# A change to a kernel

A Trainium2 kernel in raw Bass. Each change is traced through the code before it is run; then its result is given, and at the end why.

## The inputs

From the reference program:

~~~python
D_MODEL = 1024
BATCH = 1
SEQ = 512
DEPTH = 2
N_MIXERS = 2
N_A = (DEPTH + N_MIXERS - 1) // N_MIXERS
N_B = DEPTH // N_MIXERS
RWKV_HEAD = 64
RWKV_HEADS = D_MODEL // RWKV_HEAD
D_DECAY_LORA = max(32, int(round(1.8 * D_MODEL ** 0.5 / 32)) * 32)
D_AAA_LORA = max(32, int(round(1.8 * D_MODEL ** 0.5 / 32)) * 32)
D_MV_LORA = max(32, int(round(1.3 * D_MODEL ** 0.5 / 32)) * 32)
D_GATE_LORA = max(32, int(round(0.6 * D_MODEL ** 0.8 / 32)) * 32)
GN_EPS = RWKV_HEAD * 1e-5
ATT_HEADS = 16
ATT_HEAD_DIM = D_MODEL // ATT_HEADS
KV_LATENT = 128
IDX_HEADS = 8
IDX_DIM = 64
TOPK_MAX = 256
TOPK_DIV = 4
Q_BLOCK = 128
DSA_PROJ = ATT_HEADS * ATT_HEAD_DIM + KV_LATENT + IDX_HEADS * IDX_DIM + IDX_DIM + IDX_HEADS
REL_BUCKETS = 32
REL_MAX_DIST = 128
FFN_HIDDEN = -(-8 * D_MODEL // (3 * 256)) * 256
DEEPNORM_ALPHA = (2 * DEPTH) ** 0.25
DEEPNORM_BETA = (8 * DEPTH) ** -0.25
LN_EPS = 1e-5
DEPTH_2 = 1
D_CONV = D_MODEL // 2
CONV_WIDTH = 31
M_INNER = D_MODEL // 2
def setup_inputs(seed=0):
    out = dict(first_inputs(seed))
    for name, value in second_inputs(seed + 1).items():
        if name != "x":
            out[name + "_2"] = value
    return out
def setup_inputs(seed=0):
    import zlib
    import numpy as np
    out = dict(_drawn_inputs(seed))
    spreads = {}
    factors = {'rwkv_w1': 8.0,
     'rwkv_w2': 8.0,
     'rwkv_a1': 4.34,
     'rwkv_a2': 4.394,
     'rwkv_k_k': 8.0,
     'rwkv_k_a': 5.073,
     'rwkv_lnx_g': 8.0,
     'rwkv_lnx_b': 7.549,
     'dsa_kv_norm': 8.0,
     'b_ada_2': 3.035,
     'g_norm1_2': 8.0,
     'conv_dw_b_2': 8.0,
     'conv_ln_g_2': 8.0,
     'conv_ln_b_2': 8.0,
     'qk_conv_b_2': 8.0,
     'm_norm_g_2': 8.0,
     'g_norm2_2': 4.995,
     'b_rg_2': 8.0,
     'b_re_2': 7.502,
     'g_final_2': 2.756}
    for name, (base, spread) in spreads.items():
        noise = np.random.default_rng([zlib.crc32(name.encode()), seed]).standard_normal(out[name].shape)
        drawn = base * np.exp(spread * noise) if base else spread * noise
        out[name] = __import__('jax').numpy.asarray(drawn.astype(out[name].dtype))
    for name, factor in factors.items():
        out[name] = (out[name] * factor).astype(out[name].dtype)
    return out
~~~

## The kernel

This version passes the check below. Parts that the changes do not touch are left out, as marked.

~~~python
import math
from contextlib import ExitStack
import concourse.bass as bass
import numpy as np
from concourse import mybir
from concourse.alu_op_type import AluOpType as ALU
F32 = mybir.dt.float32
I32 = mybir.dt.int32
U32 = mybir.dt.uint32
F32R = mybir.dt.float32r
ACT = mybir.ActivationFunctionType
AX = mybir.AxisListType
P = 128
D = 1024
T = 512
KD = D // P
NT = T // P
HALF = 512
# ... lines 19 to 23 left out
def chain(engine, sem):
    count = [0]
    def link(ins):
        count[0] += 1
        ins.then_inc(sem, 1)
        engine.wait_ge(sem, count[0])
    return link
# ... lines 31 to 36 left out
class Room:
# ... lines 38 to 41 left out
    def sb(self, name, shape, dt=F32):
        return self.ctx.enter_context(self.nc.sbuf_tensor(f"{self.phase}_{name}", shape, dt))
    def shared(self, *tiles):
        out = []
        for name, shape, dt in tiles[:-1]:
# ... lines 47 to 49 left out
    def ps(self, name, shape):
        return self.ctx.enter_context(self.nc.psum_tensor(f"{self.phase}_{name}", shape, F32))
    def sem(self, name):
        sem = self.nc.alloc_semaphore(f"{self.phase}_{name}")
        self.sems.append(sem)
        return sem
# ... lines 56 to 70 left out
        room = Room(nc, ctx, "mod")
# ... lines 72 to 86 left out
        copied = room.sem("copied")
# ... lines 88 to 147 left out
def swiglu(nc, phase, x_in, mod, w_in, w_out, ln_g, ln_b, ident_dram, x_out, next_cond, next_w, next_b, next_mod):
    PAIRS = NF // 2
    PIECES = NF + 2
    PIECE = 6 * D // PIECES
    shift, scale, gate = (mod[n * D:(n + 1) * D] for n in (3, 4, 5))
    with ExitStack() as ctx:
        room = Room(nc, ctx, phase)
# ... lines 155 to 164 left out
        ident = room.sb("ident", [P, P])
# ... lines 166 to 180 left out
        bank = [room.ps(f"bank{i}", [P, HALF]) for i in range(8)]
# ... lines 182 to 195 left out
        with nc.Block() as block:
# ... lines 197 to 324 left out
            def _(dve):
# ... lines 326 to 345 left out
                def gate_up(n, h):
                    f = bass.ds(n, 1)
                    both, high, low = (v[:, f, :].rearrange("p a t -> p (a t)") for v in (hid, act_high, act_low))
# ... lines 349 to 397 left out
def deepnorm_rows(nc, dve, link, bank_of, y_psum, x, gt, y, st, mv, rstd, var_done, root, scaled):
    for t in range(NT):
        for j in range(NH2):
            cols = slice(j * HALF, (j + 1) * HALF)
# ... lines 402 to 418 left out
HEADS = 16
HD = D // HEADS
CHUNK = 64
NC = T // CHUNK
GN_EPS = HD * 1e-5
DECAY_SCALE = -math.exp(-0.5)
def rwkv_project(nc, room, buf, x_in, mod, w, ident_dram):
    AR, BT, KT, V, G, PC, BON = (buf[n] for n in ("AR", "BT", "KT", "V", "G", "PC", "BON"))
# ... lines 427 to 439 left out
    ident = room.sb("ident", [P, P])
# ... lines 441 to 462 left out
    bank = [room.ps(f"bank{i}", [P, HALF]) for i in range(8)]
# ... lines 464 to 480 left out
    steps = room.sem("steps")
# ... lines 482 to 495 left out
    with nc.Block() as block:
# ... lines 497 to 523 left out
        def _(pe):
# ... lines 525 to 548 left out
            for n, (name, q) in enumerate(jobs):
# ... lines 550 to 561 left out
                elif name in ("R", "K"):
                    s = 2 if name == "R" else 3
                    half = 2 * (s - 2) + q // 4
                    slot = (half + 1) % 2
# ... lines 566 to 570 left out
                elif name == "V":
                    half = 4 + q // 4
                    slot = (half + 1) % 2
# ... lines 574 to 578 left out
                elif name == "Hg":
                    pe.wait_ge(ring_loaded[1], 16 * 3 + 16 * 3)
                    rows = P if q == 0 else R_G2
# ... lines 582 to 603 left out
        def _(act):
# ... lines 605 to 631 left out
            for q in range(KD):
                nc.scalar.copy(V[:, q % 4, (q // 4) * HALF:(q // 4 + 1) * HALF], arrived("V", q)[:, :]).then_inc(act_took, 1)
            for q in range(2):
                rows = P if q == 0 else R_G2
                nc.scalar.activation(hid[0:rows, q, :], arrived("Hg", q)[0:rows, :], ACT.Sigmoid).then_inc(act_took, 1)
            for q in range(KD):
                nc.scalar.copy(G[:, q % 4, (q // 4) * HALF:(q // 4 + 1) * HALF], arrived("G", q)[:, :]).then_inc(act_took, 1)
            act.wait_ge(bonus_psum, KD)
            nc.scalar.copy(BON[:, :, :].rearrange("p t h -> p (t h)"), bank[6][:, 0:NT * HEADS]).then_inc(root_done, 1)
        @block.vector
        def _(dve):
            link = chain(dve, steps)
            link(nc.vector.memset(resets[:, :], 1.0))
            nc.vector.memset(resets[:, 0:T:CHUNK], 0.0).then_inc(consts, 1)
            link(nc.vector.memset(same_head[:, :], 0.0))
            link(nc.vector.memset(same_head[0:HD, 0:HD], 1.0))
            nc.vector.memset(same_head[HD:P, HD:P], 1.0).then_inc(consts, 1)
            link(nc.vector.memset(head_of[:, :], 0.0))
            link(nc.vector.memset(head_of[0:HD, 0:1], 1.0))
            nc.vector.memset(head_of[HD:P, 1:2], 1.0).then_inc(consts, 1)
# ... lines 652 to 672 left out
            for q in range(KD):
# ... lines 674 to 676 left out
                nc.vector.tensor_tensor(AR[:, q, 0, :], KT[:, q, :], BT[:, q, :], ALU.subtract).then_inc(logs_done, 1)
            dve.wait_ge(act_took, 2 + 2 * KD)
            for q in range(KD):
                dve.wait_ge(exps_done, q + 1)
                link(nc.vector.tensor_scalar(KT[:, q, :], V_a[:, q, :], vec[:, KA, q:q + 1], vec[:, KA1, q:q + 1], ALU.mult, ALU.add))
                link(nc.vector.tensor_tensor(KT[:, q, :], KT[:, q, :], BT[:, q, :], ALU.mult))
                nc.vector.tensor_tensor(BT[:, q, :], BT[:, q, :], V_a[:, q, :], ALU.mult).then_inc(rates_used, 1)
            dve.wait_ge(rates_used, KD)
            for q in range(KD):
                link(nc.vector.tensor_copy(PC[:, q, :], AR[:, q, 1, CHUNK - 1:T:CHUNK]))
                dve.wait_ge(job_done, number[("R", q)] + 1)
                nc.vector.tensor_tensor(AR[:, q, 1, :], AR[:, q, 1, :], bank[number[("R", q)] % 4][:, :], ALU.mult).then_inc(dve_took, 1)
            mix(4, 2)
            def directions(q):
# ... lines 691 to 695 left out
                link(nc.vector.tensor_tensor(BT[:, q, :], BT[:, q, :], kk[:, s, :], ALU.mult))
                link(nc.vector.scalar_tensor_tensor(out=AR[:, q, 0, :], in0=kk[:, s, :], scalar=-1.0, in1=AR[:, q, 0, :],
                                                    op0=ALU.mult, op1=ALU.mult))
            for q in range(KD):
# ... lines 700 to 704 left out
                link(nc.vector.tensor_tensor(KT[:, q, :], KT[:, q, :], bank[n % 4][:, :], ALU.mult))
                nc.vector.tensor_tensor(sq[:, q % 2, :], kk[:, q % 2, :], kk[:, q % 2, :], ALU.mult).then_inc(sq_done, 1)
                dve.wait_ge(sq_done, q + 1)
                nc.vector.memset(resets[:, 0:1], 0.0).then_inc(dve_took, 1)
            mix(5, 5)
            directions(KD - 2)
            directions(KD - 1)
            dve.wait_ge(dve_took, 2 * KD)
            for q in range(KD):
                if q >= 2:
                    dve.wait_ge(bonus_psum, q - 1)
                link(nc.vector.scalar_tensor_tensor(out=sq[:, q % 2, :], in0=AR[:, q, 1, :], scalar=vec[:, RK, q:q + 1], in1=KT[:, q, :],
                                                    op0=ALU.mult, op1=ALU.mult))
                nc.vector.memset(kk[:, 0, 0:1], 0.0).then_inc(rk_done, 1)
def rwkv_buffers(room):
    return {
        "AR": room.sb("AR", [P, KD, 2, T]), "BT": room.sb("BT", [P, KD, T]), "KT": room.sb("KT", [P, KD, T]),
        "V": room.sb("V", [P, NT, D]), "G": room.sb("G", [P, NT, D]), "PC": room.sb("PC", [P, KD, NC]),
# ... lines 723 to 1011 stand in the diff
    x = buf["BT"][:, :, :].rearrange("p (t a) n -> p t (a n)", t=NT)
    oT = buf["KT"][:, :, :]
    y = room.sb("y", [P, NT, D])
    gt = room.sb("gt", [P, D])
    g = room.sb("g", [P, D])
    b = room.sb("b", [P, D])
    lnx_g = room.sb("lnx_g", [P, D])
    lnx_b = room.sb("lnx_b", [P, D])
    ident = room.sb("ident", [P, P])
    mean = room.sb("mean", [P, NT, HEADS])
    var = room.sb("var", [P, NT, HEADS])
    st = room.sb("st", [P, NT, 2, 6])
    mv = room.sb("mv", [P, NT, 2])
    rstd = room.sb("rstd", [P, NT])
    bank = [room.ps(f"bank{i}", [P, HALF]) for i in range(8)]
    loaded = room.sem("loaded")
# ... lines 1028 to 1032 left out
    steps = room.sem("steps")
# ... lines 1034 to 1038 left out
    y_psum = room.sem("y_psum")
# ... lines 1040 to 1045 left out
    H = lambda v: v.rearrange("p (h i) -> p h i", h=HEADS)
    wide = lambda v: v.rearrange("p (h a) -> p h a", a=1).broadcast_to([P, HEADS, HD])
    with nc.Block() as block:
        @block.sync
        def _(sp):
            sp.dma_start(ident[:, :], ident_dram).then_inc(ident_loaded, 16)
# ... lines 1052 to 1057 left out
            sp.dma_start(x, x_in.rearrange("(t p) d -> p t d", p=P)).then_inc(loaded, 16)
# ... lines 1059 to 1063 left out
        def _(pool):
            for t in range(NT):
                nc.gpsimd.tensor_tensor(H(V[:, t, :]), H(V[:, t, :]), wide(BON[:, t, :]), ALU.mult).then_inc(bonus_done, 1)
            affine_rows(nc, pool, y, g, b, (v_loaded, 16 * 3), scaled, g_done, normed)
        @block.tensor
        def _(pe):
            pe.wait_ge(ident_loaded, 16)
            for t in range(NT):
# ... lines 1072 to 1082 left out
                for j in range(NH2):
# ... lines 1084 to 1086 left out
                    last.then_inc(y_psum, 1)
        @block.scalar
        def _(act):
            for t in range(NT):
                act.wait_ge(gn_var, t + 1)
                nc.scalar.activation(var[:, t, :], var[:, t, :], ACT.Sqrt).then_inc(gn_root, 1)
                for j in range(2):
                    act.wait_ge(oT_psum, 2 * t + j + 1)
                    nc.scalar.copy(oT[:, 4 * j:4 * j + 4, t * P:(t + 1) * P], bank[6 + j][:, :].rearrange("p (n t) -> p n t", n=4)).then_inc(oT_done, 1)
# ... lines 1096 to 1126 left out
def rwkv(nc, x_in, mod, w, ln_g, ln_b, ident_dram, masks_dram, x_out):
    with ExitStack() as ctx:
# ... lines 1129 to 1131 left out
        Y = Room(nc, ctx, "rwkv").sb("Y", [P, NT, D])
# ... lines 1133 to 1136 left out
LATENT = 128
IDX_HEADS = 8
IDX_DIM = 64
# ... lines 1140 to 1156 left out
def dsa(nc, x_in, mod, w, ln_g, ln_b, ident_dram, buckets_dram, causal_dram, rows_dram, skew_dram, x_out):
# ... lines 1158 to 1162 left out
    NK = [P * (t + 1) for t in range(NT)]
    OFF = [sum(NK[:t]) for t in range(NT)]
    SEEN = sum(NK)
    with ExitStack() as ctx:
        room = Room(nc, ctx, "dsa")
# ... lines 1168 to 1188 left out
        L = room.sb("L", [P, 2, SEEN])
# ... lines 1190 to 1193 left out
        ident = room.sb("ident", [P, P])
# ... lines 1195 to 1207 left out
        bank = [room.ps(f"bank{i}", [P, HALF]) for i in range(8)]
# ... lines 1209 to 1219 left out
        with nc.Block() as block:
# ... lines 1221 to 1264 left out
            def _(pe):
# ... lines 1266 to 1275 left out
                def project(name, q):
# ... lines 1277 to 1279 left out
                    for k in range(KD):
                        if name == "tok":
                            pe.wait_ge(s["tok_loaded"], 32)
                            out, lhs, rhs = bank[n % 4][:, 0:LATENT + IDX_HEADS], hT[:, k, q * P:(q + 1) * P], w_tok[:, k, :]
                        elif name == "kidx":
                            pe.wait_ge(s["kidx_loaded"], 32)
                            out, lhs, rhs = bank[n % 4][:, :], w_kidx[:, k, :, :].rearrange("p a i -> p (a i)"), hT[:, k, :]
                        elif name == "qidx":
                            pe.wait_ge(ring_loaded[0], 16)
                            out, lhs, rhs = bank[n % 4][:, :], ring(0)[:, k, q * P:(q + 1) * P], hT[:, k, :]
                        else:
                            slot = 1 - q // 4
                            pe.wait_ge(ring_loaded[slot], 16 if slot else 32)
                            out, lhs, rhs = bank[n % 4][:, :], ring(slot)[:, k, (q % 4) * P:(q % 4 + 1) * P], hT[:, k, :]
# ... lines 1294 to 1304 left out
                for t in range(1, NT):
                    for i in range(IDX_HEADS):
                        rows = slice(IDX_DIM * (i % 2), IDX_DIM * (i % 2 + 1))
# ... lines 1308 to 1345 left out
                def query_latents(h):
                    q, rows = h // 2, slice(HD * (h % 2), HD * (h % 2 + 1))
# ... lines 1348 to 1519 left out
M_HEADS = 4
M_INNER = D // 2
M_DIM = M_INNER // M_HEADS
CQ = D_CONV // P
RMS_EPS = 1e-6
def hybrid(nc, x_in, mod, w, ident_dram, upto_dram, pick_dram, x_out):
# ... lines 1526 to 1528 left out
    with ExitStack() as ctx:
        room = Room(nc, ctx, "hyb")
# ... lines 1531 to 1547 left out
        KOFF = [ks * T - P * (ks * (ks - 1) // 2) for ks in range(NT)]
# ... lines 1549 to 1555 left out
        cols = room.sb("cols", [P, 2, NT, M_HEADS])
# ... lines 1557 to 1561 left out
        ident = room.sb("ident", [P, P])
# ... lines 1563 to 1571 left out
        bank = [room.ps(f"bank{i}", [P, HALF]) for i in range(8)]
# ... lines 1573 to 1943 left out
    return np.repeat(np.eye(M_HEADS, dtype=np.float32)[:, :, None], P, axis=2)
# ... lines 1945 to 1950 left out
PICKS = 2
D_EXP = D // 2
EF = D_EXP // P
# ... lines 1954 to 1968 left out
    return np.repeat(row[None].astype(np.float32), P, axis=0)
# ... lines 1970 to 1978 left out
        loaded = {name: [keep.sem(f"{name}_loaded{i}") for i in range(2)] for name in raw}
# ... lines 1980 to 1997 left out
    add = room.sb("add", [P, D])
    gn = room.sb("gn", [P, D])
    ssq = room.sb("ssq", [P, NT])
    ident = room.sb("ident", [P, P])
    earlier = room.sb("earlier", [P, P])
    ones = room.sb("ones", [P, P])
    numbers = room.sb("numbers", [P, PICKS, NT, 2], I32)
    slot = room.sb("slot", [P, PICKS, NT], I32)
# ... lines 2006 to 2026 left out
    before = room.sb("before", [1, UNITS, EXPERTS])
    u_exp = room.sb("u_exp", [1, 3, UNITS])
    bank = [room.ps(f"bank{i}", [P, HALF]) for i in range(8)]
# ... lines 2030 to 2196 left out
    ident = room.sb("ident", [P, P])
    p_x = room.ps("p_x", [P, 2, HALF])
# ... lines 2199 to 2363 left out
            def halves(n, name, high_half, low, both):
                nc.vector.tensor_copy(high_half, both).then_inc(s[f"{name}_high"], 1)
                dve.wait_ge(s[f"{name}_high"], n + 1)
                low_half(nc.vector, low, both, high_half).then_inc(s[f"{name}_split"], 1)
# ... lines 2368 to 2465 left out
    def inside(name, shape, dt=F32):
        return nc.dram_tensor(name, shape, dt, kind="Internal").ap()
    def first(*names):
        return {n.split(":")[0]: a[n.split(":")[-1]][0] for n in names}
    ident = a["ident"]
# ... lines 2471 to 2499 left out
    arrays.update(ident=np.eye(P, dtype=np.float32), masks=chunk_masks(), buckets=distance_buckets(), causal=causal_block(),
                  upto=upto_block(), picks=head_picks(), earlier=earlier_block(), numbers=token_rows(), empty=empty_slots(), desc=descending())
# ... lines 2502 to 2508 left out
~~~

## The check

Each version is built for the chip and then run in the instruction-level simulator with its race detector on. The run must end, and the outputs must be finite and agree with the reference within bounds. A version can fail by a data race, a semaphore race, a deadlock, NaN or inf, wrong values, a read of memory that it has not written, or a refusal by the build. The simulator fills memory that was never written with NaN and refuses most reads of bytes that still belong to an earlier tile.

## Change 1, to the kernel above

~~~diff
--- before.py
+++ after.py
@@ -723,289 +723,269 @@
         "BON": room.sb("BON", [P, NT, HEADS]),
     }
 LEVELS = 6
-M_STRICT, M_UPTO, M_FIRST = LEVELS, LEVELS + 1, LEVELS + 2
+M_FIRST, M_FIRST_T, M_STRICT, M_UPTO, M_EYE = range(LEVELS - 1, LEVELS + 4)
 def chunk_masks():
-    i = np.arange(P)
-    early, late = i[:, None], i[None, :]
+    i = np.arange(CHUNK)
+    late, early = i[:, None], i[None, :]
     kinds = []
     for n in range(LEVELS):
         b = 1 << n
         kinds.append((early // (2 * b) == late // (2 * b)) & (late // b % 2 == 1) & (early // b % 2 == 0))
-    same = early // CHUNK == late // CHUNK
-    kinds += [same & (early < late), same & (early <= late), kinds[0].T]
-    return np.stack(kinds, axis=1).astype(np.float32)
+    kinds = kinds[1:] + [kinds[0], kinds[0].T, late < early, late <= early, late == early]
+    return np.tile(np.stack(kinds, axis=1).astype(np.float32), (2, 1, 1))
 def rwkv_chunks(nc, room, buf, Y, ident_dram, masks_dram):
     AR, BT, KT, V, PC = (buf[n] for n in ("AR", "BT", "KT", "V", "PC"))
-    GH = 4
-    def slot(q, e):
-        return q // 2 * GH + e * 2 + q % 2
-    def by_parity(v):
-        return v.rearrange("p (q e i) -> p q e i", q=KD, e=2)
-    masks = room.sb("masks", [P, LEVELS + 3, P])
+    HQ = KD // 2
+    def halves(v):
+        return v.rearrange("p (q e i) -> p e q i", e=2, i=HD)
+    def head(q, e):
+        return slice((2 * q + e) * HD, (2 * q + e + 1) * HD)
+    masks = room.sb("masks", [P, LEVELS + 4, CHUNK])
     ident = room.sb("ident", [P, P])
-    RB = room.sb("RB", [P, HEADS, P])
-    MK = room.sb("MK", [P, HEADS, 2, P])
-    XT = room.sb("XT", [P, HEADS, P])
-    X = room.sb("X", [P, 2, GH, P])
-    LT = room.sb("LT", [P, 2, GH, P])
-    LTm = room.sb("LTm", [P, 2, 2, GH, P])
-    W = room.sb("W", [P, 2, GH, P])
-    tok = [room.sb(n, [P, D]) for n in ("Btok", "Ktok")]
-    Z = room.sb("Z", [P, D])
-    U = room.sb("U", [P, D])
+    LT = room.sb("LT", [P, 2, KD, CHUNK])
+    MK = room.sb("MK", [P, 2, KD, 2, CHUNK])
+    RBB = room.sb("RBB", [P, 2, KD, 2, CHUNK])
+    ZA = room.sb("ZA", [P, 2, KD, 2, CHUNK])
+    UT = room.sb("UT", [P, 2, KD, 2, CHUNK])
+    Ktok = room.sb("Ktok", [P, D])
+    X = room.sb("X", [P, 2, KD, CHUNK])
+    XT = room.sb("XT", [P, 2, KD, CHUNK])
+    W = room.sb("W", [P, 2, KD, CHUNK])
     S = room.sb("S", [P, 2, KD, HD])
-    pB = room.ps("pB", [P, 2, HALF])
-    pK = room.ps("pK", [P, 2, HALF])
-    pL = room.ps("pL", [P, HALF])
-    p5 = room.ps("p5", [P, HALF])
-    pT = room.ps("pT", [P, 2, HALF])
-    p_w = [pB[:, 0, :], pK[:, 1, :]]
-    p_x = [pB[:, 1, :], pL[:, :]]
-    p_xt = [pK[:, 0, :], p5[:, :]]
-    loaded = room.sem("loaded")
-    s_zeroed = room.sem("s_zeroed")
-    tok_psum = room.sem("tok_psum")
-    tok_done = room.sem("tok_done")
-    b_psum = room.sem("b_psum")
-    k_psum = room.sem("k_psum")
-    l_psum = room.sem("l_psum")
-    lt_done = room.sem("lt_done")
-    prod_taken = room.sem("prod_taken")
-    x_first = room.sem("x_first")
-    ltm_done = room.sem("ltm_done")
-    w_psum = room.sem("w_psum")
-    w_done = room.sem("w_done")
-    x_psum = room.sem("x_psum")
-    x_done = room.sem("x_done")
-    z_psum = room.sem("z_psum")
-    z_done = [room.sem(f"z_done{i}") for i in range(2)]
-    u_psum = room.sem("u_psum")
-    u_done = [room.sem(f"u_done{i}") for i in range(2)]
-    s_psum = room.sem("s_psum")
-    s_done = room.sem("s_done")
-    y_psum = room.sem("y_psum")
-    y_done = room.sem("y_done")
-    steps = room.sem("steps")
-    def many(m, n=GH):
-        return m.rearrange("p (a t) -> p a t", a=1).broadcast_to([P, n, P])
-    def heads(p):
-        return p.rearrange("p (a t) -> p a t", a=GH)
-    def level_steps():
-        n = 0
-        for t in range(NT):
-            for gp in range(2):
-                for level in range(1, LEVELS):
-                    for sub in range(2):
-                        yield n, t, gp, level, sub
-                        n += 1
-    def first_step(t, gp):
-        return (t * 2 + gp) * (LEVELS - 1) * 2
+    pA, pB, pC, pD = (room.ps(n, [P, 2, HALF]) for n in ("pA", "pB", "pC", "pD"))
+    names = """loaded s_zeroed tr_psum tr_done l_psum x0_done b_psum lt_done rb_done k_psum mk_done w_psum w_done x_psum x_done
+               z_psum z_done ut_psum ut_done rg_psum rg_done gs_psum s_done y_psum y_done steps"""
+    s = {n: room.sem(n) for n in names.split()}
+    p_b = [pA, pD]
+    p_k = [pB, pC]
+    def mask(n, *shape):
+        return masks[:, n, :].rearrange("p (a b t) -> p a b t", a=1, b=1).broadcast_to([P, *shape, CHUNK])
+    def of_half(v, a):
+        return v[:, :, a * HQ:(a + 1) * HQ]
+    def pairs(p):
+        return p[:, :, :].rearrange("p e (q k t) -> p e q k t", k=2, t=CHUNK)
+    def quarter(p, a):
+        return p[:, a, :].rearrange("p (e q t) -> p e q t", e=2, t=CHUNK)
+    def turn(t, level, a):
+        return (t * (LEVELS - 1) + level - 1) * 2 + a
+    own = [slice(0, CHUNK), slice(CHUNK, P)]
     with nc.Block() as block:
         @block.sync
         def _(sp):
-            sp.dma_start(ident[:, :], ident_dram).then_inc(loaded, 16)
-            sp.dma_start(masks[:, :, :], masks_dram).then_inc(loaded, 16)
+            sp.dma_start(ident[:, :], ident_dram).then_inc(s["loaded"], 16)
+            sp.dma_start(masks[:, :, :], masks_dram).then_inc(s["loaded"], 16)
         @block.gpsimd
         def _(pool):
-            nc.gpsimd.memset(S[:, 0, :, :], 0.0).then_inc(s_zeroed, 1)
-            nc.gpsimd.memset(Z[:, :], 0.0).then_inc(s_zeroed, 1)
-            nc.gpsimd.memset(U[:, :], 0.0).then_inc(s_zeroed, 1)
-            pool.wait_ge(loaded, 32)
-            for n, t, gp, level, sub in level_steps():
-                pool.wait_ge(lt_done, (t * 2 + gp) * 2 + sub + 1)
-                if n >= 4:
-                    pool.wait_ge(w_psum, n - 3)
-                nc.gpsimd.tensor_tensor(LTm[:, sub, level % 2, :, :], LT[:, sub, :, :], many(masks[:, level, :]), ALU.mult).then_inc(ltm_done, 1)
+            nc.gpsimd.memset(S[:, 0, :, :], 0.0).then_inc(s["s_zeroed"], 1)
         @block.tensor
         def _(pe):
-            pe.wait_ge(loaded, 32)
+            def matmul(out, lhs, rhs, start=True, stop=True):
+                return nc.tensor.matmul(out, lhs, rhs, start=start, stop=stop, skip_group_check=True)
+            def transposes(t, src, into):
+                toks = slice(t * P, (t + 1) * P)
+                for q in range(KD):
+                    last = nc.tensor.transpose(into[:, q // 4, (q % 4) * P:(q % 4 + 1) * P], src(q, toks), ident[:, :])
+                last.then_inc(s["tr_psum"], 1)
+            def now(t, cc):
+                return slice(t * P + cc * CHUNK, t * P + (cc + 1) * CHUNK)
+            def products(t, a, src, p):
+                for q in range(a * HQ, (a + 1) * HQ):
+                    for cc in range(2):
+                        for e in range(2):
+                            out = p[own[cc], e, (q % HQ) * 2 * CHUNK:(q % HQ + 1) * 2 * CHUNK]
+                            last = matmul(out, src[own[e], q, now(t, cc)], AR[own[e], q, :, now(t, cc)])
+                return last
+            def passing(t):
+                for q in range(KD):
+                    for cc in range(2):
+                        for e in range(2):
+                            last = matmul(pB[own[cc], e, q * CHUNK:(q + 1) * CHUNK], AR[own[e], q, 0, now(t, cc)], BT[own[e], q, now(t, cc)])
+                last.then_inc(s["l_psum"], 1)
+            def carry(c):
+                t, cc = divmod(c, 2)
+                pe.wait_ge(s["s_zeroed"], 1)
+                if c:
+                    pe.wait_ge(s["s_done"], c)
+                if c == NC - 1:
+                    return
+                for q in range(KD):
+                    for e in range(2):
+                        last = matmul(pD[own[e], cc, q * HD:(q + 1) * HD], BT[own[e], q, now(t, cc)], S[own[e], c % 2, q, :], start=False, stop=q == KD - 1)
+                last.then_inc(s["gs_psum"], 1)
+            def read_state(c):
+                t, cc = divmod(c, 2)
+                for q in range(KD):
+                    for e in range(2):
+                        last = matmul(pC[own[cc], e, q * HD:(q + 1) * HD], AR[own[e], q, 1, now(t, cc)], S[own[e], c % 2, q, :], start=False, stop=q == KD - 1)
+                if cc:
+                    last.then_inc(s["y_psum"], 1)
+            pe.wait_ge(s["loaded"], 32)
             for t in range(NT):
-                toks = slice(t * P, (t + 1) * P)
-                for n, src in enumerate((BT, KT)):
-                    if t or n:
-                        pe.wait_ge(y_done, 4 * t)
-                        pe.wait_ge(tok_done, 2 * t + n)
-                    for q in range(KD):
-                        last = nc.tensor.transpose(pT[:, q // 4, (q % 4) * P:(q % 4 + 1) * P], src[:, q, toks], ident[:, :])
-                    last.then_inc(tok_psum, 1)
-                for gp in range(2):
-                    for sub in range(2):
-                        g = (t * 2 + gp) * 2 + sub
-                        if sub:
-                            pe.wait_ge(prod_taken, 2 * g)
-                            pe.wait_ge(lt_done, g)
-                        elif gp:
-                            pe.wait_ge(x_done, first_step(t, gp))
-                        elif t:
-                            pe.wait_ge(s_done, 2 * t)
-                            pe.wait_ge(z_done[0], 2 * t)
-                            pe.wait_ge(z_done[1], 2 * t)
-                            pe.wait_ge(u_done[0], 2 * t)
-                            pe.wait_ge(u_done[1], 2 * t)
-                        for signal, kind in ((b_psum, "b"), (k_psum, "k"), (l_psum, "l")):
-                            for e, qq in ((0, 0), (1, 0), (0, 1), (1, 1)):
-                                q, rows = gp * 4 + sub * 2 + qq, slice(HD * e, HD * (e + 1))
-                                if kind == "l":
-                                    out = (pL, p5)[e][:, qq * P:(qq + 1) * P]
-                                    last = nc.tensor.matmul(out, AR[rows, q, 0, toks], BT[rows, q, toks], start=True, stop=True)
-                                else:
-                                    src, out = (BT, pB) if kind == "b" else (KT, pK)
-                                    last = nc.tensor.matmul(out[:, e, qq * 2 * P:(qq + 1) * 2 * P], src[rows, q, toks],
-                                                            AR[rows, q, :, toks], start=True, stop=True)
-                            last.then_inc(signal, 1)
-                    pe.wait_ge(prod_taken, 2 * ((t * 2 + gp) * 2 + 2))
-                    pe.wait_ge(lt_done, (t * 2 + gp) * 2 + 2)
-                    for level in range(1, LEVELS):
-                        n0 = first_step(t, gp) + (level - 1) * 2
-                        for sub in range(2):
-                            n = n0 + sub
-                            pe.wait_ge(ltm_done, n + 1)
-                            if level == 1:
-                                pe.wait_ge(x_first, (t * 2 + gp) * 2 + sub + 1)
-                            else:
-                                pe.wait_ge(x_done, n - 1)
-                            for hh in range(GH):
-                                last = nc.tensor.matmul(p_w[sub][:, hh * P:(hh + 1) * P], LTm[:, sub, level % 2, hh, :], X[:, sub, hh, :],
-                                                        start=True, stop=True)
-                            last.then_inc(w_psum, 1)
-                        for sub in range(2):
-                            n = n0 + sub
-                            pe.wait_ge(w_done, n + 1)
-                            for hh in range(GH):
-                                h = gp * 8 + sub * GH + hh
-                                last = nc.tensor.matmul(p_xt[sub][:, hh * P:(hh + 1) * P], W[:, sub, hh, :], XT[:, h, :], start=True, stop=True)
-                            if level < LEVELS - 1:
-                                for hh in range(GH):
-                                    h = gp * 8 + sub * GH + hh
-                                    last = nc.tensor.matmul(p_x[sub][:, hh * P:(hh + 1) * P], XT[:, h, :], W[:, sub, hh, :], start=True, stop=True)
-                            last.then_inc(x_psum, 1)
-                pe.wait_ge(x_done, first_step(t + 1, 0))
-                pe.wait_ge(tok_done, 2 * t + 2)
-                for cc in range(2):
-                    c = 2 * t + cc
-                    own = slice(CHUNK * cc, CHUNK * (cc + 1))
-                    now = slice(c * CHUNK, (c + 1) * CHUNK)
-                    old, new = c % 2, (c + 1) % 2
-                    pe.wait_ge(s_zeroed, 3)
-                    if c:
-                        pe.wait_ge(s_done, c)
+                if t:
+                    pe.wait_ge(s["rg_done"], 2 * t - 1)
+                transposes(t, lambda q, toks: BT[:, q, toks], pA)
+                if t:
+                    pe.wait_ge(s["rg_done"], 2 * t)
+                transposes(t, lambda q, toks: KT[:, q, toks], pB)
+                if t:
+                    carry(2 * t - 2)
+                pe.wait_ge(s["tr_done"], 3 * t + 1)
+                transposes(t, lambda q, toks: AR[:, q, 0, toks], pA)
+                if t:
+                    read_state(2 * t - 2)
+                pe.wait_ge(s["tr_done"], 3 * t + 2)
+                passing(t)
+                if t:
+                    carry(2 * t - 1)
+                    read_state(2 * t - 1)
+                pe.wait_ge(s["tr_done"], 3 * t + 3)
+                products(t, 0, BT, pA).then_inc(s["b_psum"], 1)
+                pe.wait_ge(s["s_done"], 2 * t)
+                products(t, 1, BT, pD).then_inc(s["b_psum"], 1)
+                pe.wait_ge(s["x0_done"], t + 1)
+                products(t, 0, KT, pB).then_inc(s["k_psum"], 1)
+                pe.wait_ge(s["y_done"], 2 * t)
+                products(t, 1, KT, pC).then_inc(s["k_psum"], 1)
+                for level in range(1, LEVELS):
+                    for a in range(2):
+                        if level == 1:
+                            pe.wait_ge(s["rb_done"], 2 * t + a + 1)
+                            pe.wait_ge(s["lt_done"], 2 * t + a + 1)
+                        else:
+                            pe.wait_ge(s["x_done"], turn(t, level - 1, a) + 1)
+                        for q in range(a * HQ, (a + 1) * HQ):
+                            for e in range(2):
+                                for cc in range(2):
+                                    last = matmul(quarter(pA, a)[own[cc], e, q % HQ, :], LT[own[cc], e, q, :], X[own[cc], e, q, :])
+                        last.then_inc(s["w_psum"], 1)
+                    for a in range(2):
+                        pe.wait_ge(s["w_done"], turn(t, level, a) + 1)
+                        if level == 1:
+                            pe.wait_ge(s["mk_done"], 2 * t + 1)
+                        for q in range(a * HQ, (a + 1) * HQ):
+                            for e in range(2):
+                                for cc in range(2):
+                                    last = matmul(quarter(pB, a)[own[cc], e, q % HQ, :], W[own[cc], e, q, :], XT[own[cc], e, q, :])
+                        if level < LEVELS - 1:
+                            for q in range(a * HQ, (a + 1) * HQ):
+                                for e in range(2):
+                                    for cc in range(2):
+                                        last = matmul(quarter(pD, a)[own[cc], e, q % HQ, :], XT[own[cc], e, q, :], W[own[cc], e, q, :])
+                        last.then_inc(s["x_psum"], 1)
+                    if level == 1:
+                        pe.wait_ge(s["mk_done"], 2 * t + 2)
+                        for q in range(KD):
+                            for e in range(2):
+                                for cc in range(2):
+                                    last = matmul(pC[own[cc], e, q * CHUNK:(q + 1) * CHUNK], MK[own[cc], e, q, 0, :], V[own[cc], t, head(q, e)])
+                        last.then_inc(s["z_psum"], 1)
+                pe.wait_ge(s["z_done"], t + 1)
+                for a, p in enumerate((pA, pB)):
+                    pe.wait_ge(s["x_done"], turn(t, LEVELS - 1, a) + 1)
+                    for q in range(a * HQ, (a + 1) * HQ):
+                        for e in range(2):
+                            for cc in range(2):
+                                last = matmul(p[own[cc], e, (q % HQ) * 2 * CHUNK:(q % HQ + 1) * 2 * CHUNK], XT[own[cc], e, q, :], ZA[own[cc], e, q, :, :])
+                    last.then_inc(s["ut_psum"], 1)
+                for q in range(KD):
                     for e in range(2):
-                        rows = slice(HD * e, HD * (e + 1))
-                        if cc:
-                            pe.wait_ge(z_done[e], c)
-                        for q in range(KD):
-                            out = pB[own, e, q * HD:(q + 1) * HD]
-                            nc.tensor.matmul(out, MK[:, slot(q, e), 0, own], by_parity(V[:, t, :])[:, q, e, :], start=True, stop=False)
-                            last = nc.tensor.matmul(out, AR[rows, q, 0, now], S[rows, old, q, :], start=False, stop=True)
-                        last.then_inc(z_psum, 1)
+                        for cc in range(2):
+                            matmul(pD[own[e], cc, q * HD:(q + 1) * HD], Ktok[own[cc], head(q, e)], V[own[cc], t, head(q, e)], start=q == 0, stop=False)
+                for q in range(KD):
                     for e in range(2):
-                        pe.wait_ge(z_done[e], c + 1)
-                        if cc:
-                            pe.wait_ge(u_done[e], c)
-                        for q in range(KD):
-                            last = nc.tensor.matmul(pK[own, e, q * HD:(q + 1) * HD], XT[:, slot(q, e), own], by_parity(Z[:, :])[:, q, e, :],
-                                                    start=True, stop=True)
-                        last.then_inc(u_psum, 1)
+                        for cc in range(2):
+                            matmul(pC[own[cc], e, q * HD:(q + 1) * HD], MK[own[cc], e, q, 1, :], V[own[cc], t, head(q, e)], start=q == 0, stop=False)
+                pe.wait_ge(s["ut_done"], 2 * t + 2)
+                for q in range(KD):
                     for e in range(2):
-                        pe.wait_ge(u_done[e], c + 1)
-                        rows = slice(HD * e, HD * (e + 1))
-                        for q in range(KD):
-                            cols = slice((2 * q + e) * HD, (2 * q + e + 1) * HD)
-                            nc.tensor.matmul(pL[rows, q * HD:(q + 1) * HD], tok[1][own, cols], V[own, t, cols], start=True, stop=False)
-                            last = nc.tensor.matmul(pL[rows, q * HD:(q + 1) * HD], tok[0][own, cols], U[own, cols], start=False, stop=True)
-                    last.then_inc(s_psum, 1)
-                    if cc:
-                        pe.wait_ge(y_done, 2 * c)
+                        for cc, p in enumerate((pA, pB)):
+                            last = matmul(p[own[e], q // HQ, (q % HQ) * 2 * CHUNK:(q % HQ + 1) * 2 * CHUNK], UT[own[cc], e, q, 1, :], RBB[own[cc], e, q, :, :])
+                last.then_inc(s["rg_psum"], 1)
+                for q in range(KD):
                     for e in range(2):
-                        rows = slice(HD * e, HD * (e + 1))
-                        for q in range(KD):
-                            out = pT[own, e, q * HD:(q + 1) * HD]
-                            nc.tensor.matmul(out, MK[:, slot(q, e), 1, own], by_parity(V[:, t, :])[:, q, e, :], start=True, stop=False)
-                            nc.tensor.matmul(out, RB[:, slot(q, e), own], by_parity(U[:, :])[:, q, e, :], start=False, stop=False)
-                            last = nc.tensor.matmul(out, AR[rows, q, 1, now], S[rows, old, q, :], start=False, stop=True)
-                        last.then_inc(y_psum, 1)
+                        for cc in range(2):
+                            matmul(pD[own[e], cc, q * HD:(q + 1) * HD], RBB[own[cc], e, q, 1, :], UT[own[cc], e, q, 0, :], start=False, stop=False)
+                for q in range(KD):
+                    for e in range(2):
+                        for cc in range(2):
+                            matmul(pC[own[cc], e, q * HD:(q + 1) * HD], RBB[own[cc], e, q, 0, :], UT[own[cc], e, q, 0, :], start=False, stop=False)
+            pe.wait_ge(s["rg_done"], 2 * NT)
+            for c in (NC - 2, NC - 1):
+                carry(c)
+                read_state(c)
         @block.scalar
         def _(act):
+            def take_tokens(t, n, dst, p):
+                act.wait_ge(s["tr_psum"], 3 * t + n + 1)
+                nc.scalar.copy(dst, p[:, :, :].rearrange("p b (q e i) -> p e (b q) i", e=2, i=HD)).then_inc(s["tr_done"], 1)
+            def take_output(t):
+                act.wait_ge(s["y_psum"], t + 1)
+                for e in range(2):
+                    nc.scalar.copy(halves(Y[:, t, :])[:, e], pC[:, e, :].rearrange("p (q i) -> p q i", i=HD)).then_inc(s["y_done"], 1)
             for t in range(NT):
-                for n in range(2):
-                    act.wait_ge(tok_psum, 2 * t + n + 1)
-                    nc.scalar.copy(tok[n][:, :].rearrange("p (a n) -> p a n", a=2), pT[:, :, :]).then_inc(tok_done, 1)
-                for gp in range(2):
-                    for sub in range(2):
-                        g = (t * 2 + gp) * 2 + sub
-                        act.wait_ge(b_psum, g + 1)
-                        if gp or t:
-                            act.wait_ge(ltm_done, first_step(t, gp))
-                            act.wait_ge(x_first, (t * 2 + gp) * 2)
-                        nc.scalar.copy(LT[:, sub, :, :].rearrange("p (b a) t -> p b a t", b=2),
-                                       pB[:, :, :].rearrange("p b (a k t) -> p b a k t", k=2, t=P)[:, :, :, 0, :]).then_inc(lt_done, 1)
-                    for level in range(1, LEVELS):
-                        for sub in range(2):
-                            n = first_step(t, gp) + (level - 1) * 2 + sub
-                            act.wait_ge(w_psum, n + 1)
-                            nc.scalar.copy(W[:, sub, :, :], heads(p_w[sub])).then_inc(w_done, 1)
-                for cc in range(2):
-                    c = 2 * t + cc
-                    own = slice(CHUNK * cc, CHUNK * (cc + 1))
-                    act.wait_ge(s_zeroed, 3)
-                    act.wait_ge(z_psum, 2 * c + 1)
-                    nc.scalar.copy(by_parity(Z[own, :])[:, :, 0, :], pB[own, 0, :].rearrange("p (q i) -> p q i", q=KD)).then_inc(z_done[0], 1)
-                    act.wait_ge(u_psum, 2 * c + 1)
-                    nc.scalar.copy(by_parity(U[own, :])[:, :, 0, :], pK[own, 0, :].rearrange("p (q i) -> p q i", q=KD)).then_inc(u_done[0], 1)
+                take_tokens(t, 0, RBB[:, :, :, 1, :], pA)
+                take_tokens(t, 1, halves(Ktok[:, :]), pB)
+                take_tokens(t, 2, ZA[:, :, :, 1, :], pA)
+                if t:
+                    take_output(t - 1)
+                for a in range(2):
+                    act.wait_ge(s["b_psum"], 2 * t + a + 1)
+                    nc.scalar.copy(of_half(LT, a), pairs(p_b[a])[:, :, :, 0, :]).then_inc(s["lt_done"], 1)
+                act.wait_ge(s["z_psum"], t + 1)
+                nc.scalar.copy(ZA[:, :, :, 0, :], pC[:, :, :].rearrange("p e (q i) -> p e q i", i=HD)).then_inc(s["z_done"], 1)
+                for a, p in enumerate((pA, pB)):
+                    act.wait_ge(s["ut_psum"], 2 * t + a + 1)
                     for e in range(2):
-                        act.wait_ge(y_psum, 2 * c + e + 1)
-                        nc.scalar.copy(by_parity(Y[own, t, :])[:, :, e, :], pT[own, e, :].rearrange("p (q i) -> p q i", q=KD)).then_inc(y_done, 1)
+                        copied = nc.scalar.copy(UT[:, e, a * HQ:(a + 1) * HQ, :, :], pairs(p)[:, e])
+                    copied.then_inc(s["ut_done"], 1)
+            take_output(NT - 1)
         @block.vector
         def _(dve):
-            link = chain(dve, steps)
-            dve.wait_ge(loaded, 32)
+            link = chain(dve, s["steps"])
+            def next_state(c):
+                cc = c % 2
+                dve.wait_ge(s["gs_psum"], c + 1)
+                nc.vector.tensor_tensor(S[:, (c + 1) % 2, :, :], pD[:, cc, :].rearrange("p (q i) -> p q i", i=HD),
+                                        PC[:, :, c:c + 1].broadcast_to([P, KD, HD]), ALU.mult).then_inc(s["s_done"], 1)
+            dve.wait_ge(s["loaded"], 32)
             for t in range(NT):
-                for gp in range(2):
-                    for sub in range(2):
-                        g = (t * 2 + gp) * 2 + sub
-                        hs = slice(gp * 8 + sub * GH, gp * 8 + (sub + 1) * GH)
-                        dve.wait_ge(k_psum, g + 1)
-                        for b in range(2):
-                            h0 = gp * 8 + sub * GH + 2 * b
-                            nc.vector.tensor_tensor(MK[:, h0:h0 + 2, :, :], pK[:, b, :].rearrange("p (a k t) -> p a k t", k=2, t=P),
-                                                    masks[:, M_STRICT:M_UPTO + 1, :].rearrange("p (a k) t -> p a k t", a=1).broadcast_to([P, 2, 2, P]),
-                                                    ALU.mult)
-                        dve.wait_ge(l_psum, g + 1)
-                        for e, part in enumerate((pL, p5)):
-                            link(nc.vector.tensor_tensor(X[:, sub, 2 * e:2 * e + 2, :], part[:, 0:2 * P].rearrange("p (a t) -> p a t", a=2),
-                                                         many(masks[:, M_FIRST, :], 2), ALU.mult))
-                        nc.vector.tensor_tensor(X[:, sub, :, :], X[:, sub, :, :], many(ident[:, :]), ALU.add)
-                        dve.wait_ge(lt_done, g + 1)
-                        for b in range(2):
-                            h0 = gp * 8 + sub * GH + 2 * b
-                            part = pB[:, b, :].rearrange("p (a k t) -> p a k t", k=2, t=P)[:, :, 1, :]
-                            nc.vector.tensor_tensor(RB[:, h0:h0 + 2, :], part, many(masks[:, M_UPTO, :], 2), ALU.mult).then_inc(prod_taken, 1)
-                        link(nc.vector.tensor_tensor(XT[:, hs, :], LT[:, sub, :, :], many(masks[:, 0, :]), ALU.mult))
-                        nc.vector.tensor_tensor(XT[:, hs, :], XT[:, hs, :], many(ident[:, :]), ALU.add).then_inc(x_first, 1)
-                    for level in range(1, LEVELS):
-                        for sub in range(2):
-                            n = first_step(t, gp) + (level - 1) * 2 + sub
-                            hs = slice(gp * 8 + sub * GH, gp * 8 + (sub + 1) * GH)
-                            dve.wait_ge(x_psum, n + 1)
-                            if level < LEVELS - 1:
-                                nc.vector.tensor_tensor(X[:, sub, :, :], X[:, sub, :, :], heads(p_x[sub]), ALU.add)
-                            nc.vector.tensor_tensor(XT[:, hs, :], XT[:, hs, :], heads(p_xt[sub]), ALU.add).then_inc(x_done, 1)
-                for cc in range(2):
-                    c = 2 * t + cc
-                    own = slice(CHUNK * cc, CHUNK * (cc + 1))
-                    old, new = c % 2, (c + 1) % 2
-                    dve.wait_ge(z_psum, 2 * c + 2)
-                    nc.vector.tensor_copy(by_parity(Z[own, :])[:, :, 1, :], pB[own, 1, :].rearrange("p (q i) -> p q i", q=KD)).then_inc(z_done[1], 1)
-                    dve.wait_ge(u_psum, 2 * c + 2)
-                    nc.vector.tensor_copy(by_parity(U[own, :])[:, :, 1, :], pK[own, 1, :].rearrange("p (q i) -> p q i", q=KD)).then_inc(u_done[1], 1)
-                    dve.wait_ge(s_psum, c + 1)
-                    if c == 0:
-                        dve.wait_ge(s_zeroed, 3)
-                    if c:
-                        dve.wait_ge(y_psum, 2 * c)
-                    link(nc.vector.tensor_tensor(S[:, new, :, :], S[:, old, :, :], pL[:, :].rearrange("p (q i) -> p q i", q=KD), ALU.add))
-                    nc.vector.tensor_tensor(S[:, new, :, :], S[:, new, :, :], PC[:, :, c:c + 1].broadcast_to([P, KD, HD]),
-                                            ALU.mult).then_inc(s_done, 1)
+                if t:
+                    next_state(2 * t - 2)
+                dve.wait_ge(s["l_psum"], t + 1)
+                link(nc.vector.tensor_tensor(X[:, :, :, :], pB[:, :, :].rearrange("p e (q i) -> p e q i", i=CHUNK), mask(M_FIRST, 2, KD), ALU.mult))
+                nc.vector.tensor_tensor(X[:, :, :, :], X[:, :, :, :], mask(M_EYE, 2, KD), ALU.add).then_inc(s["x0_done"], 1)
+                if t:
+                    next_state(2 * t - 1)
+                for a in range(2):
+                    dve.wait_ge(s["b_psum"], 2 * t + a + 1)
+                    link(nc.vector.tensor_tensor(of_half(XT, a), pairs(p_b[a])[:, :, :, 0, :], mask(M_FIRST_T, 2, HQ), ALU.mult))
+                    nc.vector.tensor_tensor(of_half(RBB, a)[:, :, :, 0, :], pairs(p_b[a])[:, :, :, 1, :], mask(M_UPTO, 2, HQ), ALU.mult)
+                    dve.wait_ge(s["x0_done"], t + 1)
+                    nc.vector.tensor_tensor(of_half(XT, a), of_half(XT, a), mask(M_EYE, 2, HQ), ALU.add).then_inc(s["rb_done"], 1)
+                for a in range(2):
+                    dve.wait_ge(s["k_psum"], 2 * t + a + 1)
+                    for e in range(2):
+                        done = nc.vector.tensor_tensor(MK[:, e, a * HQ:(a + 1) * HQ, :, :], pairs(p_k[a])[:, e],
+                                                       masks[:, M_STRICT:M_UPTO + 1, :].rearrange("p (a k) t -> p a k t", a=1).broadcast_to([P, HQ, 2, CHUNK]),
+                                                       ALU.mult)
+                    done.then_inc(s["mk_done"], 1)
+                for level in range(1, LEVELS):
+                    for a in range(2):
+                        dve.wait_ge(s["w_psum"], turn(t, level, a) + 1)
+                        nc.vector.tensor_tensor(of_half(W, a), quarter(pA, a), mask(level - 1, 2, HQ), ALU.mult).then_inc(s["w_done"], 1)
+                    for a in range(2):
+                        dve.wait_ge(s["x_psum"], turn(t, level, a) + 1)
+                        if level < LEVELS - 1:
+                            nc.vector.tensor_tensor(of_half(X, a), of_half(X, a), quarter(pD, a), ALU.add)
+                        nc.vector.tensor_tensor(of_half(XT, a), of_half(XT, a), quarter(pB, a), ALU.add).then_inc(s["x_done"], 1)
+                dve.wait_ge(s["rg_psum"], t + 1)
+                for cc, p in enumerate((pA, pB)):
+                    toks = slice(t * P + cc * CHUNK, t * P + (cc + 1) * CHUNK)
+                    both = p[:, :, :].rearrange("p b (q k t) -> p (b q) k t", k=2, t=CHUNK)
+                    nc.vector.tensor_tensor(BT[:, :, toks], both[:, :, 1, :], masks[:, M_EYE, :].rearrange("p (a t) -> p a t", a=1).broadcast_to([P, KD, CHUNK]),
+                                            ALU.add)
+                    nc.vector.tensor_tensor(AR[:, :, 1, toks], AR[:, :, 1, toks], both[:, :, 0, :], ALU.add).then_inc(s["rg_done"], 1)
+            next_state(NC - 2)
 def rwkv_finish(nc, room, buf, Y, x_in, mod, w, ln_g, ln_b, ident_dram, x_out):
     V, G, BON = buf["V"], buf["G"], buf["BON"]
     w_out = buf["AR"][:, :, :, :].rearrange("p q a t -> p q (a t)")
~~~

### Trace

1. Hunks in order.
 - Masks: `chunk_masks` becomes [128, 10, 64] with rows late and columns early, and the `M_*` indices move.
 - SBUF: RB, LTm, Btok, Z and U go. RBB, ZA and UT arrive, and LT, MK, X, XT, W are indexed (e, q) with 64-token rows.
 - PSUM: pA, pB, pC, pD of two banks each replace the old eight banks. A dictionary `s` holds the semaphores.
 - Pool: only the memset of S[:,0] stays.
 - PE: transposes, `passing`, `products`, levels, z, ut, rg, and deferred `carry`/`read_state`.
 - ACT: token copies, LT, z, ut, Y.
 - DVE: `next_state`, X, XT, RBB, MK, levels, and in-place updates of BT and AR.

2. Masks. `kinds[1:]` gives indices 0..4, then kinds[0]=5, its transpose=6, strict=7, upto=8, eye=9. `range(5, 10)` matches, and the tile has LEVELS+4=10 rows. `passing` uses lhs AR[...,0] and rhs BT, so its rows are late tokens and M_FIRST (late rows) fits. `products` gives rows early and columns late. M_FIRST_T, and `late < early` with row < column, fit that. `mask(level - 1)` gives levels 1..5 the indices 0..4. This closes.

3. Does masking after the product leave the inverse right? LT is stored unmasked, so `matmul(..., LT, X)` is the full L times X. X is exactly block diagonal before the level. The masked late-early block therefore sums only over the early block, giving L21·X11. W^T·XT is (XW)^T, and XT^T·W is XW. Discarded upper entries are finite scaled products and do not survive the mask. This closes.

4. Algebra of the state. rg writes, from UT[...,1] and RBB, [U_A^T·RB, U_A^T·Btok], 64 columns each, into (q%4)*128. DVE adds slot 1 to M_EYE into BT and adds slot 0 to AR[:, :, 1]. `carry` then multiplies BT^T by S, including the old S through the identity, and `next_state` multiplies by PC. `read_state` gives (r + U_A^T·RB)^T·S. Z no longer includes A·S, and that part sits in U_A. This is the old recurrence regrouped.

5. Accumulation bits in pD and pC. `start=q == 0` for pD[own[e], cc] fires once for each of the four bank × half pairs. The Trainium skill's PSUM page says first_mm clears the whole bank on the written quadrants, and that a later matmul without it overwrites where the bit is clear. So q=0 clears, q=1..7 overwrite their own columns, and the RBB matmuls add. `carry` with start=False adds at t+1. Does anything write pD in between? At t+1 transposes use pA and pB, and `passing` uses pB. `products(t,1,BT,pD)` comes after both carries and `s_done >= 2t`. For pC, the later `products(t,1,KT,pC)` waits for `y_done >= 2t`. Both groups close.

6. PE counts, t=0. No rg wait. tr_done 1, 2, 3 release the second pA use, `passing` and `products`. `x0_done >= 1` frees pB. Level 1 waits for rb_done and lt_done 1, then 2. The second wait also covers pD before p_x uses it, and mk_done 1 covers pB. z waits for mk_done 2 and ut for z_done 1. rg waits for ut_done 2.

7. t=1 and the end. `rg_done >= 1` frees pA and `>= 2` frees pB and BT/AR for chunks 0 and 1. carry(0) sets gs_psum 1, and DVE next_state(0) gives s_done 1. `passing` gives l_psum 2 before carry(1) waits for s_done 1. gs_psum 2 leads to s_done 2, which products into pD need. After the loop, rg_done 8, carry(6) gives gs_psum 7, and the final next_state(6) gives s_done 7. carry(7) passes that wait and returns, and read_state(7) gives y_psum 4 for take_output(3). No cycle appears.

8. Can S be overwritten while read? next_state(1) writes S[:,0], read by carry(0) and read_state(0). It waits for gs_psum 2, set by carry(1), issued after read_state(0). The tensor-engine page says matmuls complete in program order. S[:,0] after the Pool memset is ordered through PE's s_zeroed wait. This closes.

9. Level banks. `quarter(pA, a)` is bank a. PE writes pA bank 1 while DVE reads bank 0. The next level's w(a) follows w_done(a) and x_done(a). p_xt and p_x for a=1 are bank 1 while DVE reads bank 0. The ut matmul into both pA banks follows w_done of both halves. Its pB write follows x_done for a=1. X at level 4 is unsignalled, but the following XT write on DVE signals x_done, and level 5 waits for it. The strict FIFO queue supports that cover.

10. Same-engine reads after writes on DVE. X is `link`ed before the eye add, and XT likewise. `dve.wait_ge(s["x0_done"], t + 1)` covers X before the levels. XT's eye add increments rb_done, which PE awaits before x_psum, so the level add sees it.

11. Rewrites of SBUF at t+1. RBB slot 1, Ktok and ZA slot 1 are overwritten after tr_psum 3t+1..3. Those increments follow every PE read of the previous tile. LT, XT and RBB slot 0 follow b_psum, and UT follows ut_psum. BT and AR columns of tile t are overwritten after rg_psum, past all raw reads. Nothing is left open.

12. Do ACT and DVE meet in one bank? ACT waits for b_psum, then copies LT from `p_b[a]`. DVE waits for the same b_psum and reads `p_b[a]` for XT and RBB. No wait orders the two. Both only read, so no bytes can change. Yet the PSUM page says read against read of one bank × quadrant by two engines also collides on silicon. The old code put `lt_done` before DVE's read of pB. This suspicion does not close by a line. It counts only if the simulator's detector treats two reads as a conflict, which the printed lines do not show.

13. TensorE row tiles. `products`, `passing` and `read_state` take row tile e into bank e. rg takes row tile cc into pA or pB, and the G group takes it into bank cc. Levels, z, ut and y place row tile cc in quadrants own[cc], and `carry` places row tile e in own[e]. Different row tiles there share a bank but not a quadrant. The measured collision is for one bank × quadrant. AWS's wording about the whole bank is stricter, so a small doubt remains.

14. Shapes and space. Every compute operand has at most the partition plus three dims. `(b q)` merges because 4·128=512. pB in `passing` spans 8·64=512 columns. PSUM is 4·2=8 banks. SBUF shrinks, since MK halves and RB, LTm, Z and U leave. No GpSimd PSUM operand exists. The builder of `masks_dram` is partly left out, and its array comes from `chunk_masks()`.

15. Weighing. Data flow, counts, written bits and algebra all close. The riskiest new access is DVE's read of p_b beside ACT's, unordered but read-only. PE's next writes there are closed by the rb_done and lt_done waits. The forecast is a pass, with a PSUM bank conflict as the main alternative.

Verdict before the run: it passes the check (chance of passing: 66 in 100).

### Result

The version failed with a data race.

~~~text
PsumBankConflict: PSUM bank conflict (core 0): DVE READ(chunks_pA) and the earlier Activation READ(chunks_pA) both use PSUM bank 0, partitions 0-31, and nothing orders them: the earlier instruction is Activation instruction #95 and engine DVE is only synchronized with Activation instructions through #94.
Prior Instruction I-5090 : ACT TensorCopy wait:S[chunks_b_psum]>=1 out=[dt.float32@chunks_LT_set:[[1024, 128], [512, 2], [1, 256]]] in=[dt.float32@chunks_pA_set:[[1024, 128], [128, 8], [1, 64]]]  update:S[chunks_lt_done]++1
Current Instruction I-5175 : DVE TensorTensor wait:S[chunks_b_psum]>=1 out=[dt.float32@chunks_XT_set:[[1024, 128], [512, 2], [1, 256]]] in=[dt.float32@chunks_pA_set:[[1024, 128], [128, 8], [1, 64]], dt.float32@chunks_masks_set+384:[[640, 128], [0, 2], [0, 4], [1, 64]]] op=AluOpType.mult  update:S[chunks_steps]++1
~~~

## Trying a fix

Step 12 found it: ACT I-5090 copies LT and DVE I-5175 forms XT, both from chunks_pA after only chunks_b_psum>=1. A repair must put DVE's reads of `p_b[a]` behind `lt_done`, which covers pA, pD, XT and RBB alike.

~~~diff
--- before.py
+++ after.py
@@ -959,4 +959,5 @@
                 for a in range(2):
                     dve.wait_ge(s["b_psum"], 2 * t + a + 1)
+                    dve.wait_ge(s["lt_done"], 2 * t + a + 1)
                     link(nc.vector.tensor_tensor(of_half(XT, a), pairs(p_b[a])[:, :, :, 0, :], mask(M_FIRST_T, 2, HQ), ALU.mult))
                     nc.vector.tensor_tensor(of_half(RBB, a)[:, :, :, 0, :], pairs(p_b[a])[:, :, :, 1, :], mask(M_UPTO, 2, HQ), ALU.mult)
~~~

`lt_done` rises once per half, so 2 * t + a + 1 names exactly ACT's copy from `p_b[a]`. ACT's copy needs only `b_psum` and earlier outputs, whose `s_done` comes before this loop on DVE, so no cycle arises. The other ACT and DVE reads of pA, pB, pC and pD are ordered through PE's waits. What remains is a later fault that the first stop hid, such as a row-tile rule or a numeric bound. Chance of passing: 85 in 100.

The patched version failed with a data race.

~~~text
PsumBankConflict: PSUM bank conflict (core 0): PE WRITE(chunks_pD) and the earlier PE WRITE(chunks_pD) both use PSUM bank 6, partitions 64-95, and nothing orders them: the earlier instruction is PE instruction #1100 and engine PE is only synchronized with PE instructions through #1069. PSUM collision: two Tensor Engine matmuls from different row tiles (stationary operands at SBUF partitions 0 and 64, tiling mode 64x64) write the same PSUM bank quadrant (partitions 64-127 and 64-127) without ordering. The PE array runs different row tiles of one tiling mode concurrently; on trn2 this is NRT error 1004 (PSUM_COLLISION) at 4 or more fp32 columns per matmul and silently wrong sums at 1-2 columns. Order the two with a semaphore wait, or put them on different banks. (neuron-cc's scheduler fences such pairs, in a pass concourse does not run; Tile serializes the accesses to each PSUM bank.)
[cut]
~~~

### A second try, on top of the first

The bank conflict on chunks_pA is gone; the first patch was right, but a PE fault it hid now shows. Bank 6 is bank 0 of pD. `rg_psum` sits on the last rg matmul, so `rg_done` orders PE through #1069. Counted on from there, the 32 G matmuls with RBB slot 1 are #1070 to #1101, and q=7, e=1, cc=0 is #1100: row tile 0 into `pD[own[1], 0]`. Next, `carry(0)` at e=1 writes that place from `BT[own[1]]`, row tile 64. Step 13 missed this pair. pC has the same slip: y matmuls use row tile cc, `read_state` uses e. A repair must let `rg_done` cover both groups; incrementing `rg_psum` on the last y matmul does so, also in the tail.

~~~diff
--- before.py
+++ after.py
@@ -900,6 +900,5 @@
                     for e in range(2):
                         for cc, p in enumerate((pA, pB)):
-                            last = matmul(p[own[e], q // HQ, (q % HQ) * 2 * CHUNK:(q % HQ + 1) * 2 * CHUNK], UT[own[cc], e, q, 1, :], RBB[own[cc], e, q, :, :])
-                last.then_inc(s["rg_psum"], 1)
+                            matmul(p[own[e], q // HQ, (q % HQ) * 2 * CHUNK:(q % HQ + 1) * 2 * CHUNK], UT[own[cc], e, q, 1, :], RBB[own[cc], e, q, :, :])
                 for q in range(KD):
                     for e in range(2):
@@ -909,5 +908,6 @@
                     for e in range(2):
                         for cc in range(2):
-                            matmul(pC[own[cc], e, q * HD:(q + 1) * HD], RBB[own[cc], e, q, 0, :], UT[own[cc], e, q, 0, :], start=False, stop=False)
+                            last = matmul(pC[own[cc], e, q * HD:(q + 1) * HD], RBB[own[cc], e, q, 0, :], UT[own[cc], e, q, 0, :], start=False, stop=False)
+                last.then_inc(s["rg_psum"], 1)
             pe.wait_ge(s["rg_done"], 2 * NT)
             for c in (NC - 2, NC - 1):
~~~

Every `carry` and `read_state` follows a wait for `rg_done` of 2t or 2 * NT, and DVE raises that only after `rg_psum`, now set behind all pD and pC matmuls of the tile. The count stays one per tile, and neither moved group waits for DVE's update, so no cycle appears. Other changes of row tile on one bank and quadrant of pA, pB, pC and pD have a wait between them. A hidden numeric or accumulation fault remains possible, since no run has reached the outputs. Chance of passing: 84 in 100.

The patched version passed the check.

The pass confirms both waits together; the patched version was not run on a chip, and the second patch was not tested alone. "Must" is too strong in both causes: ACT could read after DVE, and an increment of its own on the last y matmul could order PE. The last patch cures the PE fault but over-orders: DVE's BT and AR update loses its overlap with the G and y groups.

## Why change 1 failed

The PSUM page's rule is per bank and quadrant: no two engines at once, reads included, and no two TensorE writes from different row tiles of one tiling mode, for which queue order is not enough. `lt_done` kept the engines apart before. The old pL got one row tile per chunk, with `s_done` before the next.

A chip would be harmed if the accesses overlap: the page measured ScalarE read with VectorE read raising PSUM_COLLISION, status 1004, with mostly wrong data for the colliding readers. It measured error 1004 for the row tiles at four or more fp32 columns per matmul.

The trace in hindsight. Step 12 found the exact pair but said it counts only if the detector "treats two reads as a conflict, which the printed lines do not show". The PSUM page includes read against read, and the old code held `dve.wait_ge(lt_done, g + 1)` before DVE's read of pB. Step 15 then called it "unordered but read-only" and kept a bank conflict only as the main alternative to its forecast of a pass.

Step 5's account of the written bits stands, but "Both groups close" looked only for other writers. Step 13 listed G by bank and `carry` by quadrant: "Different row tiles there share a bank but not a quadrant". Within each group that holds. Between them it does not, since G writes both quadrant pairs from row tile cc and `carry` comes back with row tile e. The y group and `read_state` meet in pC the same way. Completion in program order, on which step 8 leans, does not keep different row tiles apart.

Step 9 leans on DVE's FIFO for the unsignalled X write at level 4. The only reader of X at level 5 is PE's w matmul, which waits for a later DVE instruction's `x_done`. The FIFO wording concerns order in the queue, and that closing stands.

To carry over. When a rewrite lets ScalarE and VectorE both take a matmul result from one PSUM bank, look for an order between the two engines, direct or through a third, and not only a wait from the matmul to each; two reads of one bank and quadrant conflict. When two groups of matmuls write one bank and quadrant, whether or not an accumulation stays open between them, compare their row tiles; where they differ within one tiling mode, TensorE needs a semaphore wait or an explicit drain between the groups, or the groups need different banks or quadrants.
